# A change to a kernel

A Trainium2 kernel in raw Bass for eight cores. Each change is traced through the code before it is run; then its result is given, and at the end why.

## The inputs

From the reference program:

~~~python
D_MODEL = 1024
BATCH = 8
SEQ = 8192
DEPTH = 2
DEC_BATCH = 8
DEC_SEQ = 64
PAST_LEN = 4096
CHUNK = 64
N_AB_LAYERS = (DEPTH + 1) // 2
N_C_LAYERS = DEPTH // 2
D_REC = D_MODEL // 2
REC_HEADS = 8
REC_BLOCK = D_REC // REC_HEADS
REC_CONV = 4
LRU_C = 8.0
D_CONV = D_MODEL // 2
CONV_WIDTH = 31
N_HEADS = 16
N_KV = 4
GROUP = N_HEADS // N_KV
HEAD_DIM = 64
WINDOW = 128
WIN_CHUNKS = WINDOW // CHUNK
D_FF = ((8 * D_MODEL // 3 + 255) // 256) * 256
ALPHA = (2 * DEPTH) ** 0.25
BETA = (8 * DEPTH) ** -0.25
LN_EPS = 1e-5
NEG_INF = -1e30
D_IN_AB = 2 * D_REC + 2 * D_CONV
D_Q = N_HEADS * HEAD_DIM
D_KV = N_KV * HEAD_DIM
kernel_name = 'hybrid_rglru_conformer_swa_step'
def setup_inputs(seed: int = 0) -> dict:
    key = jax.random.key(seed)
    ks = iter(jax.random.split(key, 40))
    def nrm(shape, scale):
        return scale * jax.random.normal(next(ks), shape, jnp.float32)
    win_rows = min(WINDOW, PAST_LEN)
    ua = jax.random.uniform(next(ks), (N_AB_LAYERS, D_REC), jnp.float32, 0.9, 0.999)
    sig = ua ** (1.0 / LRU_C)
    rec_lambda = jnp.log(sig) - jnp.log1p(-sig)
    w_qk = nrm((N_C_LAYERS, D_MODEL, D_Q + D_KV), D_MODEL ** -0.5)
    w_v = nrm((N_C_LAYERS, D_MODEL, D_KV), BETA * D_MODEL ** -0.5)
    return {
        'x_prompt': nrm((BATCH, SEQ, D_MODEL), 1.0),
        'x_sample': nrm((DEC_BATCH, DEC_SEQ, D_MODEL), 1.0),
        'state_rec_h': nrm((N_AB_LAYERS, DEC_BATCH, D_REC), 0.5),
        'state_rec_conv': nrm((N_AB_LAYERS, DEC_BATCH, REC_CONV - 1, D_REC), 1.0),
        'state_cf_conv': nrm((N_AB_LAYERS, DEC_BATCH, CONV_WIDTH - 1, D_CONV), 1.0),
        'cache_k': nrm((N_C_LAYERS, DEC_BATCH, win_rows, N_KV, HEAD_DIM), 1.0),
        'cache_v': nrm((N_C_LAYERS, DEC_BATCH, win_rows, N_KV, HEAD_DIM), BETA),
        'w_in_ab': nrm((N_AB_LAYERS, D_MODEL, D_IN_AB), D_MODEL ** -0.5),
        'rec_conv_w': nrm((N_AB_LAYERS, REC_CONV, D_REC), REC_CONV ** -0.5),
        'rec_conv_b': nrm((N_AB_LAYERS, D_REC), 0.02),
        'rec_gate_a_w': nrm((N_AB_LAYERS, REC_HEADS, REC_BLOCK, REC_BLOCK), REC_BLOCK ** -0.5),
        'rec_gate_a_b': nrm((N_AB_LAYERS, D_REC), 0.02),
        'rec_gate_x_w': nrm((N_AB_LAYERS, REC_HEADS, REC_BLOCK, REC_BLOCK), REC_BLOCK ** -0.5),
        'rec_gate_x_b': nrm((N_AB_LAYERS, D_REC), 0.02),
        'rec_lambda': rec_lambda,
        'cf_conv_w': nrm((N_AB_LAYERS, CONV_WIDTH, D_CONV), CONV_WIDTH ** -0.5),
        'cf_conv_b': nrm((N_AB_LAYERS, D_CONV), 0.02),
        'cf_norm_g': 1.0 + nrm((N_AB_LAYERS, D_CONV), 0.02),
        'cf_norm_b': nrm((N_AB_LAYERS, D_CONV), 0.02),
        'w_out_ab': nrm((N_AB_LAYERS, D_REC + D_CONV, D_MODEL), BETA * (D_REC + D_CONV) ** -0.5),
        'w_qkv': jnp.concatenate([w_qk, w_v], axis=-1),
        'attn_sinks': nrm((N_C_LAYERS, N_HEADS), 0.5),
        'w_out_c': nrm((N_C_LAYERS, D_Q, D_MODEL), BETA * D_Q ** -0.5),
        'ln_mix_g': 1.0 + nrm((DEPTH, D_MODEL), 0.02),
        'ln_mix_b': nrm((DEPTH, D_MODEL), 0.02),
        'w_ff_gate': nrm((DEPTH, D_MODEL, D_FF), BETA * D_MODEL ** -0.5),
        'w_ff_up': nrm((DEPTH, D_MODEL, D_FF), BETA * D_MODEL ** -0.5),
        'w_ff_down': nrm((DEPTH, D_FF, D_MODEL), BETA * D_FF ** -0.5),
        'ln_ff_g': 1.0 + nrm((DEPTH, D_MODEL), 0.02),
        'ln_ff_b': nrm((DEPTH, D_MODEL), 0.02),
    }
~~~

## The kernel

This version passes the check below. Parts that the changes do not touch are left out, as marked.

~~~python
import contextlib
import numpy as np
import concourse.bass as bass
import concourse.mybir as mybir
from concourse.bass_utils import run_bass_kernel_spmd
F32 = mybir.dt.float32
BF16 = mybir.dt.bfloat16
AF = mybir.ActivationFunctionType
ALU = mybir.AluOpType
AX = mybir.AxisListType
D = 1024
SEQ = 8192
NCORE = 8
DEC = 64
# ... lines 15 to 22 left out
SB_BASE = 16512
# ... lines 24 to 33 left out
C_RCW, C_RCB, C_GAB, C_GXB, C_LAM, C_CFB, C_CFG, C_CFBE, C_LNG, C_LNB = 0, 16, 20, 24, 28, 32, 36, 40, 44, 76
NCOL = 108
class Op:
    __slots__ = ("eng", "fn", "waits", "semkey", "seq", "needs_inc", "value", "is_dma")
class Prog:
# ... lines 39 to 49 left out
    def region(self, ap):
# ... lines 51 to 63 left out
        p1 = p0 + pat[0][1]
# ... lines 65 to 89 left out
    def _deps(self, op, reads, writes):
        deps = []
        for kind, aps in (("w", writes), ("r", reads)):
            for ap in aps:
                key, p0, p1, lo, hi = self.region(ap)
# ... lines 95 to 121 left out
    def _add_waits(self, op, deps):
        w = self.waited[op.eng]
        for rop, kind in deps:
# ... lines 125 to 133 left out
            op.waits.append(rop)
# ... lines 135 to 145 left out
    def dma(self, q, sem, fn, reads=(), writes=()):
        if self.dry:
            return None
        o = Op()
        o.eng, o.fn, o.waits, o.semkey, o.is_dma = q, fn, [], "dma:" + sem, True
        o.seq = self.semseq.get(sem, 0)
        self.semseq[sem] = o.seq + 1
        o.needs_inc, o.value = True, 16 * (o.seq + 1)
        deps = self._deps(o, reads, writes)
        prev = self.lastdma.get(sem)
        if prev is not None:
            deps.append((prev, "raw"))
        self.lastdma[sem] = o
        self._add_waits(o, deps)
        self.ops[q].append(o)
        return o
    def wait_all(self, eng, oplist):
# ... lines 163 to 169 left out
        self.ops[eng].append(o)
    def emit(self):
# ... lines 172 to 180 left out
        with contextlib.ExitStack() as es:
            sems = {}
            for e in self.ENGS:
                sems[e] = es.enter_context(nc.semaphore("s_" + e))
            for s in self.semseq:
                sems["dma:" + s] = es.enter_context(nc.semaphore("d_" + s))
            block = es.enter_context(nc.Block())
            def run(ename):
                def body(eng):
                    for o in self.ops[ename]:
                        for w in o.waits:
                            eng.wait_ge(sems[w.semkey], w.value)
                        if o.fn is None:
# ... lines 194 to 204 left out
            block.sync(run("sp"))
class Clock:
    def __init__(self):
        self.now = 0.0
# ... lines 209 to 211 left out
    def at(self, dt, fn, tag=None):
        self.due.append((self.now + dt, self.n, tag, fn))
        self.n += 1
# ... lines 215 to 224 left out
    def adv(self, dt):
        self.now += dt
        if self.depth == 0:
            self._run(lambda d: d[0] <= self.now)
    def flush(self, tag=None):
        assert self.depth == 0
        tags = [d for d in self.due if tag is None or d[2] == tag]
        if tags:
            last = max(d[0] for d in tags)
            self._run(lambda d: d[0] <= last)
            if any(tag is None or d[2] == tag for d in self.due):
# ... lines 236 to 238 left out
def _build(n_tiles, seq, order):
    nc = bass.Bass("TRN2", target_bir_lowering=False)
    P = Prog(nc, dry=order is None)
    ck = Clock()
    def din(name, shape, dt=F32):
        return nc.dram_tensor(name, list(shape), dt, kind="ExternalInput").ap()
    def dout(name, shape, dt=F32):
        return nc.dram_tensor(name, list(shape), dt, kind="ExternalOutput").ap()
    x_d = din("x", [seq, D])
    xs_d = din("xs", [DEC, D])
# ... lines 249 to 252 left out
    ones_d = din("ones", [128, 128])
    dist_d = din("dist", [128, 256])
    pcol_d = din("pcol", [128, NCOL])
    lntab_d = din("lntab", [4, 128, 2 * D])
    gates_d = din("gates", [128, 8 * 128])
    sinkb_d = din("sinkb", [128, NHEAD])
    st_rc_d = din("st_rc", [128, 12])
# ... lines 260 to 263 left out
    ck_d = din("ck", [128, 256])
    cv_d = din("cv", [128, 256])
    y_d = dout("y", [seq, D])
    ys_d = dout("ys", [DEC, D])
# ... lines 268 to 273 left out
    roc_d = nc.dram_tensor("roc_d", [n_tiles + 1, 128, 8 * 512], BF16, kind="Internal").ap()
    cur = [SB_BASE]
    def sb(name, shape, dt):
        esz = mybir.dt.size(dt)
        n = 1
        for s in shape[1:]:
            n *= s
        off = (cur[0] + 63) // 64 * 64
        cur[0] = off + n * esz
        assert cur[0] <= SB_END, (name, cur[0])
        t = nc.alloc_sbuf_tensor_at(name, list(shape), dt, offset=off)
        P.sbuf_addr[t.name] = off
        return t
# ... lines 287 to 289 left out
    pcol = sb("pcolt", [128, NCOL], F32)
    hcol = sb("hcolt", [128, 8], F32)
    sinkb = sb("sinkbt", [128, NHEAD], F32)
    negsink = sb("negsink", [128, NHEAD], F32)
    cpv = sb("cpv", [128, 8], F32)
    epsb = sb("epsb", [128, 1], F32)
    oneb = sb("oneb", [128, 1], F32)
    sm = sb("sm", [128, 256], F32)
# ... lines 298 to 316 stand in the diff
    s_hT = sb("s_hT", [128, NJ, DEC], BF16)
    s_qT = sb("s_qT", [128, 8, DEC], BF16)
    s_kT = sb("s_kT", [128, 2, 128 + DEC], BF16)
    s_vb = sb("s_vb", [128, 2, 256], BF16)
    s_sg = sb("s_sg", [128, 2, DEC], F32)
    cur[0] = BASE
# ... lines 323 to 340 stand in the diff
        o.gy = sb(tag + "gy", [128, 4, n], F32)
        xc = [sb(f"{tag}xc{c}", [128, n], F32) for c in range(3)]
        o.xc = [xc[c % 3] for c in range(4)]
        if n == 512:
            o.rr = [sb(f"{tag}rr{c}", [128, n], F32) for c in range(4)]
            o.ii = [sb(f"{tag}ii{c}", [128, n], F32) for c in range(4)]
        else:
            o.rr = [dist[:, c * n:(c + 1) * n] for c in range(4)]
            o.ii = [sm[:, c * n:(c + 1) * n] for c in range(4)]
# ... lines 350 to 363 stand in the diff
            self.ids, self.i = list(ids), 0
        def next(self):
            b = ps[self.ids[self.i % len(self.ids)]]
            self.i += 1
            return b
    def mm(out, lhsT, rhs, start, stop):
        P.op("pe", lambda e: e.matmul(out, lhsT, rhs, start=start, stop=stop), [lhsT, rhs], [out], start=start)
    def tr(out, in_, n):
        idn = ident[0:n, 0:n]
        P.op("pe", lambda e: e.transpose(out, in_, idn), [in_, idn], [out])
# ... lines 374 to 376 left out
    def act(out, in_, func, bias=None, scale=None, accum=None):
        rd = [in_]
        kw = {}
        if bias is not None:
            kw["bias"] = bias
            if not isinstance(bias, float):
                rd.append(bias)
        if scale is not None:
            kw["scale"] = scale
            if not isinstance(scale, float):
                rd.append(scale)
        wr = [out]
        if accum is not None:
            kw["accum_out"] = accum
            wr.append(accum)
        P.op("act", lambda e: e.activation(out, in_, func, **kw), rd, wr)
    def tt_op(eng, out, a, b, op):
        P.op(eng, lambda e: e.tensor_tensor(out, a, b, op), [a, b], [out])
    def ts_op(eng, out, a, s1, s2, op0, op1=None):
        rd = [a] + [s for s in (s1, s2) if s is not None and not isinstance(s, float)]
        if op1 is None:
            P.op(eng, lambda e: e.tensor_scalar(out, a, s1, None, op0), rd, [out])
        else:
            P.op(eng, lambda e: e.tensor_scalar(out, a, s1, s2, op0, op1), rd, [out])
    def stt(out, a, s, b, op0, op1):
        rd = [a, b] + ([] if isinstance(s, float) else [s])
        P.op("dve", lambda e: e.scalar_tensor_tensor(out, a, s, b, op0, op1), rd, [out])
    def recip(ap):
        P.op("dve", lambda e: e.reciprocal(ap, ap), [ap], [ap])
    def cp(eng, out, in_):
        if eng == "act":
            act(out, in_, AF.Copy)
        else:
            P.op(eng, lambda e: e.tensor_copy(out, in_), [in_], [out])
    def mset(ap, v):
        P.op("pool", lambda e: e.memset(ap, v), [], [ap])
    def dma(q, sem, out, in_):
        return P.dma(q, sem, lambda e: e.dma_start(out=out, in_=in_), [in_], [out])
# ... lines 415 to 418 left out
    def pump():
        if order is None:
            return
        base = min([len(seq_rec)] + list(held.values()))
        lim = min(base + RING - 1, len(order) - 1)
        while nload[0] <= lim:
            g = nload[0]
            dma("sp", f"ring{g % RING}", ring[g % RING][:, :], tape16[order[g]])
            nload[0] += 1
    def take(pids):
        p0 = len(seq_rec)
        for i, pid in enumerate(pids):
            held[pid] = p0 + i
            seq_rec.append(pid)
        if order is None:
            while nload[0] < len(seq_rec):
                g = nload[0]
                dma("sp", f"ring{g % RING}", ring[g % RING][:, :], tape16[seq_rec[g]])
                nload[0] += 1
        else:
            assert order[p0:p0 + len(pids)] == list(pids)
            assert len(seq_rec) - min(held.values()) <= RING
            pump()
        return [ring[(p0 + i) % RING] for i in range(len(pids))]
    def drop(pid):
        del held[pid]
        pump()
    dma("sp", "c0", pcol[:, :], pcol_d)
    dma("sp", "c1", ident[:, :], ident_d)
    for nb in range(4):
        dma("pool", f"x{nb}", axnb[nb][:, :], x_d[nb * 128:(nb + 1) * 128, :])
    for i in range(4):
        dma("pool", f"w{i}", win[:, i, :], res32[i])
# ... lines 452 to 465 stand in the diff
            dma("pool", f"v{i}", toep[:, i, :], toep32[i])
        ts_op("dve", win[:, 2, :], win[:, 2, :], 0.5, None, ALU.mult)
        ts_op("dve", negsink[:, :], sinkb[:, :], -1.0, None, ALU.mult)
        ts_op("dve", hcol[:, :], pcol[:, C_GAB:C_GAB + 8], 0.5, None, ALU.mult)
        lam = pcol[:, C_LAM:C_LAM + 4]
        s_abs, s_y, s_z, s_z2, s_p, s_m = (sm[:, 4 * i:4 * i + 4] for i in range(6))
        ts_op("dve", s_m, lam, -1.0, None, ALU.mult)
        tt_op("dve", s_abs, lam, s_m, ALU.max)
        act(s_y, s_abs, AF.Exp, scale=-1.0)
        ts_op("dve", s_z, s_y, 2.0, None, ALU.add)
        recip(s_z)
        tt_op("dve", s_z, s_z, s_y, ALU.mult)
        tt_op("dve", s_z2, s_z, s_z, ALU.mult)
        ts_op("dve", s_p, s_z2, 1.0 / 9.0, 1.0 / 7.0, ALU.mult, ALU.add)
        for cst in (1.0 / 5.0, 1.0 / 3.0, 1.0):
            tt_op("dve", s_p, s_p, s_z2, ALU.mult)
            ts_op("dve", s_p, s_p, cst, None, ALU.add)
        tt_op("dve", s_p, s_p, s_z, ALU.mult)
        ts_op("dve", s_m, s_m, 0.0, None, ALU.max)
        stt(s_p, s_p, 2.0, s_m, ALU.mult, ALU.add)
        ts_op("dve", cpv[:, 0:4], s_p, -4.0, None, ALU.mult)
        ts_op("dve", cpv[:, 4:8], s_p, -8.0, None, ALU.mult)
    nconv = [0]
    def convert(n):
        for _ in range(n):
# ... lines 491 to 494 left out
            dma("pool", f"cv{i % 12}", tape16[i], tape32[i])
    def x_load(ab, nb, src):
        pt = min(ab.n, 128)
        dma("pool", f"x{nb}", axnb[nb][0:pt, :], src[nb * 128:nb * 128 + pt, :])
    def x_tr(ab, nb, banks):
        pt = min(ab.n, 128)
        tbb = banks.next()[:, :].bitcast(BF16)
        for kc in range(8):
            trb(tbb[:, kc * 128:kc * 128 + pt], axnb[nb][0:pt, kc * 128:(kc + 1) * 128], pt)
        cp("dve" if nb % 2 else "act", ab.xT[:, :, nb * 128:nb * 128 + pt],
           tbb[:, :].rearrange("p (c q) -> p c q", q=128)[:, :, 0:pt])
    def dtr(out, in_):
        P.op("dve", lambda e: e.transpose(out, in_), [in_], [out])
    def head(ab, t, is_last, oi, banks):
# ... lines 509 to 530 stand in the diff
            for kc in range(8):
                mm(b2[:, 0:n], wv[2][:, kc, c * 128:(c + 1) * 128], ab.xT[:, kc, 0:n], kc == 0, kc == 7)
            act(sg[:, 0:n], b1[:, 0:n], AF.Tanh, scale=0.5)
            stt(gt[:, 0:n], sg[:, 0:n], 1.0, b2[:, 0:n], ALU.add, ALU.mult)
            if is_last:
                stt(ab.g32[:, c, :], sg[:, n - 30:n], 1.0, b2[:, n - 30:n], ALU.add, ALU.mult)
            dtr(ab.gT[:, c, 1:1 + nbl, :].rearrange("p b c -> p (b c)"), gt[:, 0:n])
        def gates(c):
            b1, b2 = banks.next(), banks.next()
            mm(b1[:, 0:n], gatesb[:, c, :], ab.xcb[c][:, 0:n], True, True)
            mm(b2[:, 0:n], gatesb[:, 4 + c, :], ab.xcb[c][:, 0:n], True, True)
            rr, ii, a2 = ab.rr[c], ab.ii[c], ab.a2[c]
            act(rr[:, 0:n], b1[:, 0:n], AF.Tanh, bias=hcol[:, c:c + 1], scale=0.5)
            act(ii[:, 0:n], b2[:, 0:n], AF.Tanh, bias=hcol[:, 4 + c:5 + c], scale=0.5)
            act(a2[:, 0:n], rr[:, 0:n], AF.Exp, bias=cpv[:, 4 + c:5 + c], scale=cpv[:, 4 + c:5 + c])
            act(rr[:, 0:n], rr[:, 0:n], AF.Exp, bias=cpv[:, c:c + 1], scale=cpv[:, c:c + 1])
            ts_op("pool", a2[:, 0:n], a2[:, 0:n], 1.0, 0.0, ALU.min, ALU.max)
            stt(ii[:, 0:n], ii[:, 0:n], 1.0, ab.xc[c][:, 0:n], ALU.add, ALU.mult)
        def yr(c):
            b = banks.next()
            for kc in range(8):
                mm(b[:, 0:n], wv[3][:, kc, c * 128:(c + 1) * 128], ab.xT[:, kc, 0:n], kc == 0, kc == 7)
            act(ab.gy[:, c, 0:n], b[:, 0:n], AF.Gelu_apprx_tanh)
        def root(c):
            act(ab.a2[c][:, 0:n], ab.a2[c][:, 0:n], AF.Sqrt, bias=oneb[:, :], scale=-1.0)
        def rec(c):
            rr, ii, a2 = ab.rr[c], ab.ii[c], ab.a2[c]
            stt(a2[:, 0:n], ii[:, 0:n], 0.5, a2[:, 0:n], ALU.mult, ALU.mult)
            hi_, da_, du_, h0_ = ii[:, 0:n], rr[:, 0:n], a2[:, 0:n], ab.h[:, c:c + 1]
            P.op("dve", lambda e, hi_=hi_, da_=da_, du_=du_, h0_=h0_: e.tensor_tensor_scan(hi_, da_, du_, h0_, ALU.mult, ALU.add),
                 [da_, du_, h0_], [hi_])
            cp("dve", ab.h[:, c:c + 1], ii[:, n - 1:n])
            tt_op("pool", rob[:, c, 0:n], ii[:, 0:n], ab.gy[:, c, 0:n], ALU.mult)
        def conv(c):
            v = toep[:, c, :].rearrange("p (h g n) -> p h g n", h=2, n=128)
            b = banks.next()
            for g in range(32):
                o_ = b[:, g * nbl:(g + 1) * nbl]
                mm(o_, v[:, 0, g, :], ab.gT[:, c, 1:1 + nbl, g], True, False)
# ... lines 570 to 583 stand in the diff
            tt_op("dve", var, mean, mean, ALU.mult)
            stt(var, s2[:, 0:n], 1.0 / 512.0, var, ALU.mult, ALU.subtract)
        def varroot():
            act(var, var, AF.Sqrt, bias=epsb[:, :])
# ... lines 588 to 612 stand in the diff
            for c in range(4):
                tr(b[0:30, c * 128:(c + 1) * 128], ab.g32[:, c, 0:30], 128)
            cp("dve", outb[2][0:30, :], b[0:30, :])
            final_ops.append(dma("sp", "so2", ocf_d[oi], outb[2][0:30, :]))
        J.ab, J.t = ab, t
        J.xr, J.glu, J.gates, J.yr, J.root, J.rec, J.conv, J.stats = xr, glu, gates, yr, root, rec, conv, stats
        J.moments, J.varroot, J.norm, J.silu, J.store_ro, J.outs = moments, varroot, norm, silu, store_ro, outs
        J.is_last = is_last
        return J
    def ctx_of(t, n, oi):
        o = Obj()
        o.t, o.n, o.oi = t, n, oi
        o.pt = min(n, 128)
        o.nb = (n + 127) // 128
# ... lines 627 to 636 left out
    def ln_stats(cx, nb, pb, slot):
        pt = cx.pt
        for half in range(2):
            xs_ = cx.res[0:pt, nb, half * 512:(half + 1) * 512]
            stt(xs_, xs_, ALPHA, pb[half][0:pt, :], ALU.mult, ALU.add)
        for half in range(2):
            o_ = smv[0:pt, slot, 6 * half:6 + 6 * half]
            i_ = cx.res[0:pt, nb, half * 512:(half + 1) * 512]
            P.op("dve", lambda e, o_=o_, i_=i_: e.bn_stats(o_, i_), [i_], [o_])
        stat, mv = smv[0:pt, slot, 0:12], smv[0:pt, slot, 12:14]
        P.op("dve", lambda e: e.bn_aggr(mv, stat), [stat], [mv])
    xnb_no = [0]
    ln_busy = [0.0]
    def ln_tail(cx, blocks, slot, li, tab, dst, tag, ydst):
        pt, k = cx.pt, len(blocks)
        rs, nmr = smv[0:pt, slot:slot + k, 14:15], smv[0:pt, slot:slot + k, 15:16]
        def s1():
# ... lines 654 to 661 stand in the diff
            rs1, nmr1 = smv[0:pt, slot + i, 14:15], smv[0:pt, slot + i, 15:16]
            xb_ = xnb[xnb_no[0] % 2]
            xnb_no[0] += 1
            def s2(nb=nb, row=row, rs1=rs1, nmr1=nmr1, xb_=xb_):
                if ydst is None:
                    act(xb_[0:pt, :], row, AF.Identity, bias=nmr1, scale=rs1)
                    ts_op("pool", row, row, rs1, nmr1, ALU.mult, ALU.add)
                    tt_op("pool", row, row, tab[0:pt, 0:D], ALU.mult)
                    tt_op("pool", row, row, tab[0:pt, D:2 * D], ALU.add)
                else:
                    act(row, row, AF.Identity, bias=nmr1, scale=rs1)
                    tt_op("pool", row, row, tab[0:pt, 0:D], ALU.mult)
                    tt_op("pool", row, row, tab[0:pt, D:2 * D], ALU.add)
                    final_ops.append(dma("pool", f"yo{nb}" if cx.n == 512 else "yos", ydst[nb * 128:nb * 128 + pt, :], row))
                if nb == cx.nb - 1 and cx.next_tab is not None:
                    dma("pool", "lnt%d" % cx.next_tab[0], lnt[cx.next_tab[0]][:, :], lntab_d[cx.next_tab[1]])
            def s3(nb=nb, xb_=xb_):
                gcol = pcol[:, C_LNG + 8 * li:C_LNG + 8 * li + 8]
                bcol = pcol[:, C_LNB + 8 * li:C_LNB + 8 * li + 8]
                tbb = lnbanks.next()[:, :].bitcast(BF16)
                for kc in range(8):
                    trb(tbb[:, kc * 128:kc * 128 + pt], xb_[0:pt, kc * 128:(kc + 1) * 128], pt)
                ck.adv(0.45)
                for kc in range(8):
                    o_ = dst[:, kc, nb * 128:nb * 128 + pt]
                    i_ = tbb[:, kc * 128:kc * 128 + pt]
                    if kc < 6:
# ... lines 689 to 697 stand in the diff
        batch = li % 2 == 0
        last_cx, last_nb = cxs[-1], cxs[-1].nb - 1
        for cx in cxs:
            yd = None if ydst is None else ydst(cx)
            base = ln_slots(cx.nb)
            for nb in range(cx.nb):
                pt = cx.pt
                pb = [dbanks.next(), dbanks.next()]
                fin = cx is last_cx and nb == last_nb
                for k in range(nk):
                    for half in range(2):
                        mm(pb[half][0:pt, :], src(cx, k)[:, nb * 128:nb * 128 + pt], wrhs(slots, k, half), k == 0, k == nk - 1)
                    if k % 4 == 3 or k == nk - 1:
                        ck.adv(0.216 * 2 * (k % 4 + 1))
# ... lines 712 to 714 left out
                ln_stats(cx, nb, pb, base + nb)
                if not batch:
                    ln_tail(cx, [nb], base + nb, li, lnt[tabs], dst(cx), tag, yd)
            if batch:
                ln_tail(cx, list(range(cx.nb)), base, li, lnt[tabs], dst(cx), tag, yd)
    def proj_out(cxs, base, src, li, tabs, dst, tag):
        pids = list(range(base, base + 4))
# ... lines 722 to 727 left out
    def ffn_gu(cxs, layer, src, tanh):
        pg = PC_GU0 if layer == 0 else PC_GU1
        for j in range(NJ):
# ... lines 731 to 733 left out
            for cx in cxs:
# ... lines 735 to 741 left out
                s_ = sgt[j % 2][:, 0:n] if n == 512 else cx.sg[:, j % 2, :]
                for kc in range(8):
                    mm(og, v[:, 0, kc, :], src(cx)[:, kc, 0:n], kc == 0, kc == 7)
                if n == 512:
                    ck.adv(1.73)
                    if tanh:
                        act(s_, og, AF.Tanh, scale=0.5)
                        stt(s_, s_, 1.0, og, ALU.add, ALU.mult)
                    else:
                        act(s_, og, AF.Silu)
                for kc in range(8):
                    mm(ou, v[:, 1, kc, :], src(cx)[:, kc, 0:n], kc == 0, kc == 7)
                ck.adv(1.73 if n == 512 else 0.5)
                if n != 512:
                    if tanh:
                        act(s_, og, AF.Tanh, scale=0.5)
                        stt(s_, s_, 1.0, og, ALU.add, ALU.mult)
                    else:
                        act(s_, og, AF.Silu)
                if tanh:
                    stt(cx.hT[:, j, 0:n], ou, 0.5, s_, ALU.mult, ALU.mult)
                else:
                    tt_op("dve", cx.hT[:, j, 0:n], s_, ou, ALU.mult)
            drop(pg + j)
    def ffn_down(cxs, layer, tabs, dst, tag, ydst=None):
        pd = PC_WD0 if layer == 0 else PC_WD1
        pids = list(range(pd, pd + 11))
# ... lines 769 to 774 left out
    def qkv(cxs, src):
        for q2 in range(4):
            v = take([PC_Q + q2])[0][:, :].rearrange("p (k n) -> p k n", n=256)
            for cx in cxs:
                for c2 in range(2):
                    b = dbanks.next()
                    for kc in range(8):
                        mm(b[:, 0:cx.n], v[:, kc, c2 * 128:(c2 + 1) * 128], src(cx)[:, kc, 0:cx.n], kc == 0, kc == 7)
                    ck.adv(1.73 if cx.n == 512 else 0.3)
                    act(cx.qT[:, q2 * 2 + c2, 0:cx.n], b[:, 0:cx.n], AF.Identity, scale=0.125)
# ... lines 785 to 787 left out
        for cx in cxs:
            for c in range(2):
                b = dbanks.next()
                for kc in range(8):
                    mm(b[:, 0:cx.n], v[:, kc, c * 128:(c + 1) * 128], src(cx)[:, kc, 0:cx.n], kc == 0, kc == 7)
                ck.adv(1.73 if cx.n == 512 else 0.3)
                cp("dve", cx.kT[:, c, 128:128 + cx.n], b[:, 0:cx.n])
        for cx in cxs:
            for nb in range(cx.nb):
                pt = cx.pt
                b = dbanks.next()
                need_k = cx.last and nb == cx.nb - 1
                for kc in range(8):
                    mm(b[0:pt, 256:512], src(cx)[:, kc, nb * 128:nb * 128 + pt], v2[:, kc, :], kc == 0, kc == 7)
                if need_k:
                    for kc in range(8):
                        mm(b[0:pt, 0:256], src(cx)[:, kc, nb * 128:nb * 128 + pt], v[:, kc, :], kc == 0, kc == 7)
                ck.adv(0.9)
                act(cx.vbuf[0:pt, 1 + nb, :], b[0:pt, 256:512], AF.Copy)
                if need_k:
                    kvo = sgt[0]
                    cp("dve", kvo[0:pt, :], b[0:pt, :])
                    r0 = 128 - pt
                    final_ops.append(dma("sp", "so3", ok_d[cx.oi][r0:128, :], kvo[0:pt, 0:256]))
                    final_ops.append(dma("sp", "so4", ov_d[cx.oi][r0:128, :], kvo[0:pt, 256:512]))
        drop(PC_KV)
        drop(PC_KV + 1)
    sbanks, tbanks, obank = Banks([4, 5]), Banks([6]), ps[7]
    unit_no = [0]
# ... lines 817 to 824 stand in the diff
        blocks = [(qb * 128, 128, qb), (qb * 128 + 128, QN, qb + 1)]
        d0 = 0
        if cx.first and qb == 0:
            blocks = blocks[1:]
            d0 = 128
        ks = blocks[0][0]
        nk = sum(b[1] for b in blocks)
        mx = smA[0:QN, par, 0:8]
# ... lines 833 to 835 left out
        def s_job(hp):
            bb = [sbanks.next(), sbanks.next()]
            for hh in range(2):
                pr = slice(hh * 64, hh * 64 + 64)
                mm(bb[hh][0:QN, 0:nk], cx.qT[pr, 4 * hg + hp, qb * 128:qb * 128 + QN], cx.kT[pr, hg, ks:ks + nk], True, True)
            ck.adv(0.12)
            for hh in range(2):
                l = hh * 4 + hp
                stt(sbb[0:QN, l, 0:nk], dist[0:QN, d0:d0 + nk], -SLOPES[hg * 8 + l], bb[hh][0:QN, 0:nk], ALU.mult, ALU.add)
        def m_job():
            sin_ = sbb[0:QN, :, 0:nk]
            P.op("dve", lambda e: e.tensor_reduce(mx, sin_, AX.X, ALU.max), [sin_], [mx])
            stt(negm, mx, -1.0, negsink[0:QN, hg * 8:hg * 8 + 8], ALU.mult, ALU.min)
            tt_op("dve", se, negm, sinkb[0:QN, hg * 8:hg * 8 + 8], ALU.add)
        def e_job(hp):
            if hp == 0:
                act(se, se, AF.Exp)
            for l in (hp, hp + 4):
                act(pbf[0:QN, l, 0:nk], sbb[0:QN, l, 0:nk], AF.Exp, bias=smA[0:QN, par, 8 + l:9 + l],
                    accum=smA[0:QN, par, 24 + l:25 + l])
        def r_job():
            tt_op("dve", se, se, rsum, ALU.add)
            recip(se)
        def t_job(h2):
# ... lines 860 to 864 left out
            ck.adv(0.45)
            full = all(b[1] == 128 for b in blocks) and QN == 128 and len(blocks) == 2
            if full:
                cp("act", pT[h2][:, :, :].rearrange("p a q -> p (a q)"), tb[:, :])
            else:
                tv = tb[:, :].rearrange("p (i b q) -> p i b q", b=2, q=128)
                pv = pT[h2][:, :, :].rearrange("p (i b) q -> p i b q", b=2)
                for bi, (kcol, kn, vblk) in enumerate(blocks):
                    cp("act", pv[0:kn, :, bi, 0:QN], tv[0:kn, :, bi, 0:QN])
        def v_job(h2):
            for i, l in enumerate((2 * h2, 2 * h2 + 4, 2 * h2 + 1, 2 * h2 + 5)):
                kv = 2 * hg + l // 4
                for bi, (kcol, kn, vblk) in enumerate(blocks):
                    mm(obank[0:QN, l * 64:(l + 1) * 64], pT[h2][0:kn, 2 * i + bi, 0:QN],
                       cx.vbuf[0:kn, vblk, kv * 64:kv * 64 + 64], bi == 0, bi == len(blocks) - 1)
            ck.adv(0.25)
        def o_job():
            rden = se.unsqueeze(2).broadcast_to([QN, 8, 64])
            tt_op("dve", otok[0:QN, hg * 512:(hg + 1) * 512].rearrange("p (h d) -> p h d", d=64),
                  obank[0:QN, :].rearrange("p (h d) -> p h d", d=64), rden, ALU.mult)
        def x_job():
            tb = tbanks.next()[:, :].bitcast(BF16)
            for oc in range(8):
# ... lines 888 to 898 stand in the diff
    def x_src(i):
# ... lines 900 to 963 stand in the diff
        cx.res = resb[t % 3]
        cx.xz, cx.xy, cx.hT, cx.qT, cx.kT, cx.vbuf = xTb[0], xTb[1], hT, qT, kT, vbuf
        cx.first, cx.last = t == 0, t == n_tiles - 1
        cxs.append(cx)
    cs = ctx_of(n_tiles, DEC, 1)
    cs.first, cs.last = False, True
    cs.res, cs.xz, cs.xy, cs.hT, cs.qT, cs.kT, cs.vbuf, cs.sg = s_res, s_xz, s_xy, s_hT, s_qT, s_kT, s_vb, s_sg
    ride = min(2, n_tiles - 1)
    def group(t):
        return [cxs[t]] + ([cs] if t == ride else [])
    def load_res(t):
        for nb in range(4):
            dma("sp", f"r{nb}", cxs[t].res[:, nb, :], x_d[t * 512 + nb * 128:t * 512 + (nb + 1) * 128, :])
        if t == ride:
            dma("sp", "c2", cs.res[0:DEC, 0, :], xs_d)
    def load_roc(t):
        dma("sp", "rl", qT[:, :, :].rearrange("p c n -> p (c n)"), roc_d[t])
        if t == ride:
            dma("sp", "c3", cs.qT[:, :, :], roc_d[n_tiles].rearrange("p (c n) -> p c n", n=512)[:, :, 0:DEC])
# ... lines 983 to 985 left out
        for cx in g:
            cx.next_tab = None
        g[-1].next_tab = nt
    def projA(t):
        g = group(t)
        tabs_next(g, (0, 1))
        proj_out(g, PC_WOUT, lambda c, k: c.qT[:, k, :], 0, 0, xz, f"a{t}")
    def projC(t):
        g = group(t)
        tabs_next(g, None if t == n_tiles - 2 else (1, 3))
        proj_out(g, PC_WOC, lambda c, k: c.qT[:, k, :], 2, 1, xz, f"c{t}")
    def down0(t):
        g = group(t)
        tabs_next(g, (0, 0) if t < n_tiles - 1 else None)
        ffn_down(g, 0, 0, xy, f"f{t}")
    def down1(t):
        g = group(t)
        tabs_next(g, (1, 2) if t < n_tiles - 2 else None)
        ffn_down(g, 1, 1, lambda c: None, f"y{t}", lambda c: ys_d if c.oi else y_d[c.t * 512:(c.t + 1) * 512, :])
    def gu0(t):
        ck.flush(f"a{t}")
        ffn_gu(group(t), 0, xz, True)
    def gu1(t, tanh=False):
        ck.flush(f"c{t}")
        ffn_gu(group(t), 1, xz, tanh)
    def qkv_(t):
        ck.flush(f"f{t}")
        qkv(group(t), xy)
    def att(t):
        attention(group(t), 10.5, f"at{t}")
    def kv_shift():
        cp("pool", kT[:, :, 0:128], kT[:, :, 512:640])
        cp("pool", vbuf[:, 0, :], vbuf[:, 4, :])
    dma("sp", "c2", dist[:, :], dist_d)
    dma("pool", "lnt0", lnt[0][:, :], lntab_d[0])
    load_roc(0)
    load_res(0)
    dma("pool", "lnt1", lnt[1][:, :], lntab_d[2])
    mset(kT[:, :, 0:128], 0.0)
    mset(vbuf[:, 0, :], 0.0)
    dma("pool", "sk", cs.kT[:, :, 0:128], st_kT_d.rearrange("p (c k) -> p c k", k=128))
    dma("pool", "sv", cs.vbuf[:, 0, :], st_v_d)
    final_ops.append(dma("sp", "so5", ok_d[1][0:64, :], ck_d[64:128, :]))
    final_ops.append(dma("sp", "so6", ov_d[1][0:64, :], cv_d[64:128, :]))
# ... lines 1030 to 1036 left out
    end = n_tiles - 1
    for t in range(end):
        att(t)
        gu0(t + 1)
        ck.flush(f"at{t}")
        if t > 0:
            ck.flush(f"y{t - 1}")
# ... lines 1044 to 1054 left out
        else:
# ... lines 1056 to 1061 left out
            ck.flush(f"at{t + 1}")
# ... lines 1063 to 1066 left out
    ck.flush()
    P.wait_all("sp", final_ops + list(P.lastdma.values()))
    P.wait_all("act", final_ops)
    if order is not None:
        P.emit()
    return nc, seq_rec
def build_program(n_tiles=SEQ // 512, seq=SEQ):
    _, order = _build(n_tiles, seq, None)
    nc, order2 = _build(n_tiles, seq, list(order))
    assert order2 == order
    return nc
def _pieces(inp):
    f = np.float32
    tape = np.zeros((NPIECE, 128, PIECE), f)
    res = np.zeros((4, 128, 4096), f)
# ... lines 1082 to 1085 left out
    for g, c0 in enumerate((0, 1536, 1024, 512)):
        res[g] = kmajor(w_in, c0, 512).reshape(128, 4096)
# ... lines 1088 to 1122 left out
def _shared_inputs(inp):
# ... lines 1124 to 1136 left out
    pcol = np.zeros((128, NCOL), f)
# ... lines 1138 to 1163 left out
def _core_inputs(inp, b, seq):
# ... lines 1165 to 1175 left out
    ck = inp["cache_k"][0, b]
# ... lines 1177 to 1183 left out
def run(inp, ncores=NCORE, seq=SEQ):
# ... lines 1185 to 1195 left out
    res = run_bass_kernel_spmd(nc, in_maps, core_ids=list(range(ncores)))
# ... lines 1197 to 1211 left out
~~~

## The check

Each version is built for the chip and then run in the instruction-level simulator with its race detector on. The run must end, and the outputs must be finite and agree with the reference within bounds. A version can fail by a data race, a semaphore race, a deadlock, NaN or inf, wrong values, a read of memory that it has not written, or a refusal by the build. The simulator fills memory that was never written with NaN and refuses most reads of bytes that still belong to an earlier tile.

## Change 1, to the kernel above

~~~diff
--- before.py
+++ after.py
@@ -298,19 +298,21 @@
     smA = sb("smA", [128, 2, 32], F32)
     BASE = cur[0]
     ring = [sb(f"ring{s}", [128, PIECE], BF16) for s in range(RING)]
-    resb = [sb(f"res{i}", [128, 4, D], F32) for i in range(3)]
+    TOEP = cur[0]
+    resb = [sb("res0", [128, 4, D], F32)]
     xTb = [sb(f"xT{i}", [128, 8, 512], BF16) for i in range(2)]
+    qT = sb("qT", [128, 8, 512], BF16)
+    lnt = [sb(f"lnt{i}", [128, 2 * D], F32) for i in range(2)]
+    xnb = [sb(f"xnb{i}", [128, D], BF16) for i in range(2)]
+    sgt = [sb(f"sgt{i}", [128, 512], F32) for i in range(2)]
     hT = sb("hT", [128, NJ, 512], BF16)
-    qT = sb("qT", [128, 8, 512], BF16)
+    resb += [sb(f"res{i}", [128, 4, D], F32) for i in (1, 2)]
     kT = sb("kT", [128, 2, 640], BF16)
     vbuf = sb("vbuf", [128, 5, 256], BF16)
-    lnt = [sb(f"lnt{i}", [128, 2 * D], F32) for i in range(2)]
     sbb = sb("sbb", [128, 8, 256], F32)
     pbf = sb("pbf", [128, 8, 256], BF16)
     pT = [sb(f"pT{i}", [128, 8, 128], BF16) for i in range(2)]
     otok = sb("otok", [128, D], BF16)
-    xnb = [sb(f"xnb{i}", [128, D], BF16) for i in range(2)]
-    sgt = [sb(f"sgt{i}", [128, 512], F32) for i in range(2)]
     s_res = sb("s_res", [128, 1, D], F32)
     s_xz = sb("s_xz", [128, 8, DEC], BF16)
     s_xy = sb("s_xy", [128, 8, DEC], BF16)
@@ -323,18 +325,24 @@
     win = sb("win", [128, 4, 4096], BF16)
     axT = sb("axT", [128, 8, 512], BF16)
     axnb = [sb(f"axnb{i}", [128, D], BF16) for i in range(4)]
-    asg = [sb(f"asg{i}", [128, 512], F32) for i in range(2)]
+    assert cur[0] <= TOEP
+    cur[0] = TOEP
     toep = sb("toep", [128, 4, 8192], BF16)
     gatesb = sb("gatesb", [128, 8, 128], BF16)
     ones = sb("onest", [128, 128], F32)
+    asg = sb("asg", [128, 512], F32)
     gtmp = sb("gtmp", [128, 512], BF16)
     rob = sb("rob", [128, 4, 512], BF16)
     cnb = sb("cnb", [128, 4, 512], BF16)
-    def abufs(tag, n, xT_):
+    sqb = sb("sqb", [128, 4, 512], F32)
+    ccb = [sb("ccb0", [128, 4, 512], F32)]
+    ALIAS = cur[0]
+    ccb.append(sb("ccb1", [128, 4, 512], F32))
+    def abufs(tag, n):
         o = Obj()
         o.n = n
-        o.xT = xT_ if xT_ is not None else sb(tag + "xT", [128, 8, n], BF16)
-        o.xr = sb(tag + "xr_buf", [128, 4, 3 + n], F32)
+        o.xr = [sb(f"{tag}xr{c}", [128, 3 + n], F32) for c in range(2)]
+        o.rh = sb(tag + "rh", [128, 4, 3], F32)
         o.gT = sb(tag + "gT", [128, 4, 1 + n // 32, 32], BF16)
         o.g32 = sb(tag + "g32", [128, 4, 30], F32)
         o.h = sb(tag + "hstate", [128, 4], F32)
@@ -350,14 +358,18 @@
         o.a2 = [sb(f"{tag}a2{c}", [128, n], F32) for c in range(4)]
         xcb = [sb(f"{tag}xcb{c}", [128, n], BF16) for c in range(3)]
         o.xcb = [xcb[c % 3] for c in range(4)]
-        o.cc = sb(tag + "cc", [128, 4, n], F32)
-        sq = sb(f"{tag}sq", [128, n], F32)
-        o.sq = [sq, sq]
         o.mean = sb(tag + "mean", [128, n], F32)
         o.var = sb(tag + "var", [128, n], F32)
         return o
-    AP_ = abufs("p_", 512, axT)
-    AS_ = abufs("s_", DEC, None)
+    AP_ = abufs("p_", 512)
+    AP_.xT = axT
+    P1_END = cur[0]
+    cur[0] = ALIAS
+    AS_ = abufs("s_", DEC)
+    AS_.xT = cnb[:, 0, :].rearrange("p (k n) -> p k n", n=DEC)
+    AS_.cc = sb("s_cc", [128, 4, DEC], F32)
+    assert cur[0] <= ALIAS + 8192
+    cur[0] = P1_END
     ps = [nc.alloc_psum_tensor(f"ps{i}", [128, 512], F32) for i in range(8)]
     class Banks:
         def __init__(self, ids):
@@ -452,14 +464,14 @@
         if i == 0:
             mset(epsb[:, :], LN_EPS)
             mset(oneb[:, :], 1.0)
-            mset(AP_.xr[:, :, 0:3], 0.0)
+            mset(AP_.rh[:, :, :], 0.0)
             mset(AP_.gT[:, :, 0, :], 0.0)
             mset(AP_.h[:, :], 0.0)
     cp("dve", identb[:, :], ident[:, :])
     def late_consts():
         dma("sp", "c3", sinkb[:, :], sinkb_d)
         dma("sp", "c4", ones[:, :], ones_d)
-        gst = AP_.cc[:, 0:2, :].rearrange("p a b -> p (a b)")
+        gst = ccb[0][:, 0:2, :].rearrange("p a b -> p (a b)")
         dma("sp", "c5", gst, gates_d)
         cp("pool", gatesb[:, :, :].rearrange("p a b -> p (a b)"), gst)
         for i in range(4):
@@ -509,22 +521,25 @@
         n, nbl = ab.n, ab.n // 32
         wv = [win[:, i, :].rearrange("p (k n) -> p k n", n=512) for i in range(4)]
         s1, s2 = ps[6], ps[7]
+        cc = ccb[max(0, t - 1) % 2] if n == 512 else ab.cc
         J = Obj()
         def xr(c):
             b = banks.next()
             for kc in range(8):
                 mm(b[:, 0:n], wv[0][:, kc, c * 128:(c + 1) * 128], ab.xT[:, kc, 0:n], kc == 0, kc == 7)
-            act(ab.xr[:, c, 3:3 + n], b[:, 0:n], AF.Copy)
+            xr_ = ab.xr[c % 2]
+            cp("dve", xr_[:, 0:3], ab.rh[:, c, :])
+            act(xr_[:, 3:3 + n], b[:, 0:n], AF.Copy)
             w = lambda k: pcol[:, C_RCW + 4 * c + k:C_RCW + 4 * c + k + 1]
             xc = ab.xc[c]
-            ts_op("dve", xc[:, 0:n], ab.xr[:, c, 0:n], w(0), pcol[:, C_RCB + c:C_RCB + c + 1], ALU.mult, ALU.add)
+            ts_op("dve", xc[:, 0:n], xr_[:, 0:n], w(0), pcol[:, C_RCB + c:C_RCB + c + 1], ALU.mult, ALU.add)
             for k in range(1, 4):
-                stt(xc[:, 0:n], ab.xr[:, c, k:k + n], w(k), xc[:, 0:n], ALU.mult, ALU.add)
+                stt(xc[:, 0:n], xr_[:, k:k + n], w(k), xc[:, 0:n], ALU.mult, ALU.add)
             cp("pool", ab.xcb[c][:, 0:n], xc[:, 0:n])
-            cp("pool", ab.xr[:, c, 0:3], ab.xr[:, c, n:n + 3])
+            cp("pool", ab.rh[:, c, :], xr_[:, n:n + 3])
         def glu(c):
             b1, b2 = banks.next(), banks.next()
-            sg = asg[c % 2]
+            sg = asg
             gt = gtmp
             for kc in range(8):
                 mm(b1[:, 0:n], wv[1][:, kc, c * 128:(c + 1) * 128], ab.xT[:, kc, 0:n], kc == 0, kc == 7)
@@ -570,14 +585,14 @@
                 mm(o_, v[:, 1, g, :], ab.gT[:, c, 0:nbl, g], False, True)
             if ab.n == 512:
                 cp("pool", ab.gT[:, c, 0, :], ab.gT[:, c, nbl, :])
-            cc_ = ab.cc[:, c, 0:n]
+            cc_ = cc[:, c, 0:n]
             dtr(cc_.rearrange("p (b t) -> p b t", t=32), b[:, 0:n].rearrange("p (g b) -> p b g", b=nbl))
             bcol = pcol[:, C_CFB + c:C_CFB + c + 1]
-            act(ab.sq[c % 2][:, 0:n], cc_, AF.Square, bias=bcol)
-            ts_op("pool", cc_, cc_, bcol, None, ALU.add)
+            act(sqb[:, c, 0:n], cc_, AF.Square, bias=bcol)
+            act(cc_, cc_, AF.Identity, bias=bcol)
         def stats(c):
-            mm(s1[:, 0:n], ones[:, :], ab.cc[:, c, 0:n], c == 0, c == 3)
-            mm(s2[:, 0:n], ones[:, :], ab.sq[c % 2][:, 0:n], c == 0, c == 3)
+            mm(s1[:, 0:n], ones[:, :], cc[:, c, 0:n], c == 0, c == 3)
+            mm(s2[:, 0:n], ones[:, :], sqb[:, c, 0:n], c == 0, c == 3)
         mean, var = ab.mean[:, 0:n], ab.var[:, 0:n]
         def moments():
             ts_op("dve", mean, s1[:, 0:n], 1.0 / 512.0, None, ALU.mult)
@@ -588,25 +603,25 @@
         def norm():
             recip(var)
             for c in range(4):
-                cc_ = ab.cc[:, c, 0:n]
+                cc_ = cc[:, c, 0:n]
                 tt_op("pool", cc_, cc_, mean, ALU.subtract)
                 tt_op("dve", cc_, cc_, var, ALU.mult)
         def silu():
             for c in range(4):
-                act(cnb[:, c, 0:n], ab.cc[:, c, 0:n], AF.Silu, bias=pcol[:, C_CFBE + c:C_CFBE + c + 1],
+                act(cnb[:, c, 0:n], cc[:, c, 0:n], AF.Silu, bias=pcol[:, C_CFBE + c:C_CFBE + c + 1],
                     scale=pcol[:, C_CFG + c:C_CFG + c + 1])
             dma("sp", "roc1", roc_d[t].rearrange("p (c n) -> p c n", n=512)[:, 4:8, 0:n], cnb[:, :, 0:n])
         def store_ro():
             dma("sp", "roc0", roc_d[t].rearrange("p (c n) -> p c n", n=512)[:, 0:4, 0:n], rob[:, :, 0:n])
         def outs():
-            outb = [AP_.mean, AP_.var, asg[0]] if oi == 0 else [AP_.cc[:, 0, :], AP_.cc[:, 1, :], AP_.cc[:, 2, :]]
+            outb = [AP_.a2[0], AP_.a2[1], AP_.a2[2]] if oi == 0 else [AP_.mean, AP_.var, sqb[:, 3, :]]
             b = banks.next()
             tr(b[0:4, 0:128], ab.h[:, 0:4], 128)
             cp("dve", outb[0][0:4, 0:128], b[0:4, 0:128])
             final_ops.append(dma("sp", "so0", oh_d[oi], outb[0][0:4, 0:128]))
             b = banks.next()
             for c in range(4):
-                tr(b[0:3, c * 128:(c + 1) * 128], ab.xr[:, c, 0:3], 128)
+                tr(b[0:3, c * 128:(c + 1) * 128], ab.rh[:, c, :], 128)
             cp("dve", outb[1][0:3, :], b[0:3, :])
             final_ops.append(dma("sp", "so1", orc_d[oi], outb[1][0:3, :]))
             b = banks.next()
@@ -654,8 +669,8 @@
             act(rs, smv[0:pt, slot:slot + k, 13:14], AF.Sqrt, bias=epsb[0:pt, :])
             recip(rs)
             stt(nmr, smv[0:pt, slot:slot + k, 12:13], -1.0, rs, ALU.mult, ALU.mult)
-        lead = max(3.3, ln_busy[0] - ck.now)
-        ln_busy[0] = ck.now + lead + 2.6 * k
+        lead = max(4.5, ln_busy[0] - ck.now)
+        ln_busy[0] = ck.now + lead + 3.0 * k
         ck.at(lead, s1, tag)
         for i, nb in enumerate(blocks):
             row = cx.res[0:pt, nb, :]
@@ -689,9 +704,9 @@
                         ts_op("dve", o_, i_, gcol[:, kc:kc + 1], bcol[:, kc:kc + 1], ALU.mult, ALU.add)
                     else:
                         act(o_, i_, AF.Identity, bias=bcol[:, kc:kc + 1], scale=gcol[:, kc:kc + 1])
-            ck.at(lead + 1.1 + 2.6 * i, s2, tag)
+            ck.at(lead + 2.5 + 3.0 * i, s2, tag)
             if ydst is None:
-                ck.at(lead + 3.4 + 2.6 * i, s3, tag)
+                ck.at(lead + 6.5 + 3.0 * i, s3, tag)
     dbanks = Banks([0, 1, 2, 3])
     def proj(cxs, pids, nk, src, wrhs, drops, li, tabs, dst, tag, ydst=None):
         slots = take(pids)
@@ -817,8 +832,8 @@
     def attention(cxs, period, tag):
         units = [(cx, qb, hg) for cx in cxs for qb in range(cx.nb) for hg in range(2)]
         for i, (cx, qb, hg) in enumerate(units):
-            attn_unit(cx, qb, hg, period * i, period / 11.0, tag)
-    def attn_unit(cx, qb, hg, t0, f, tag):
+            attn_unit(cx, qb, hg, period * i, period / 11.0, tag, i == len(units) - 1)
+    def attn_unit(cx, qb, hg, t0, f, tag, final):
         QN = cx.pt
         par = unit_no[0] % 2
         unit_no[0] += 1
@@ -888,11 +903,11 @@
                 trb(tb[:, oc * 128:oc * 128 + QN], otok[0:QN, oc * 128:(oc + 1) * 128], QN)
             ck.adv(0.45)
             cp("dve", cx.qT[:, :, qb * 128:qb * 128 + QN], tb[:, :].rearrange("p (c q) -> p c q", q=128)[:, :, 0:QN])
-        plan = [(0.0, s_job, 0), (1.4, s_job, 1), (2.8, s_job, 2), (4.2, s_job, 3), (4.6, m_job, None),
-                (8.6, e_job, 0), (9.4, e_job, 1), (10.2, e_job, 2), (11.0, e_job, 3), (12.0, t_job, 0),
-                (12.6, r_job, None), (13.8, t_job, 1), (14.2, v_job, 0), (16.0, v_job, 1), (16.5, o_job, None)]
+        plan = [(0.0, s_job, 0), (1.6, s_job, 1), (3.2, s_job, 2), (4.8, s_job, 3), (5.4, m_job, None),
+                (8.8, e_job, 0), (9.6, e_job, 1), (10.4, e_job, 2), (11.2, e_job, 3), (12.4, t_job, 0),
+                (12.6, r_job, None), (15.4, t_job, 1), (15.6, v_job, 0), (18.2, v_job, 1), (18.6, o_job, None)]
         if hg == 1:
-            plan.append((18.8, x_job, None))
+            plan.append((21.0 if final else 26.0, x_job, None))
         for dt, fn, a in plan:
             ck.at(t0 + dt * f, fn if a is None else (lambda fn=fn, a=a: fn(a)), tag)
     abank = Banks([0, 1, 2, 3, 4, 5])
@@ -900,64 +915,69 @@
         return xs_d if i == n_tiles else x_d[i * 512:(i + 1) * 512, :]
     late_consts()
     def sample_init():
-        dma("sp", "c2", AS_.xr[:, :, 0:3], st_rc_d.rearrange("p (c k) -> p c k", k=3))
+        dma("sp", "c2", AS_.rh[:, :, :], st_rc_d.rearrange("p (c k) -> p c k", k=3))
         dma("sp", "c3", AS_.h[:, :], st_h_d)
         dma("pool", "scf", gtmp[:, 0:128], st_cf_d)
         for c in range(4):
             dtr(AS_.gT[:, c, 0, :], gtmp[:, c * 32:(c + 1) * 32])
     per = -(-NPIECE // max(1, n_tiles - 1))
-    items = [head(AP_ if i < n_tiles else AS_, i, i >= n_tiles - 1, 0 if i < n_tiles else 1, abank)
-             for i in range(n_tiles + 1)]
+    order1 = [0, n_tiles] + list(range(1, n_tiles))
+    items = [head(AP_ if t < n_tiles else AS_, t, t >= n_tiles - 1, 0 if t < n_tiles else 1, abank) for t in order1]
     M = n_tiles + 1
     for nb in range(4):
         x_tr(AP_, nb, abank)
-    for i in range(M + 2):
+    for i in range(M + 1):
         cur_ = items[i] if i < M else None
-        p1 = items[i - 1] if 0 < i <= M else None
-        p2 = items[i - 2] if 1 < i else None
+        p1 = items[i - 1] if i > 0 else None
+        p2 = items[i - 2] if i > 1 else None
         nx = items[i + 1] if i + 1 < M else None
         if nx is not None:
             for nb in range(max(1, nx.ab.n // 128)):
-                x_load(nx.ab, nb, x_src(i + 1))
+                x_load(nx.ab, nb, x_src(nx.t))
         if i > 0:
             convert(per)
-        if i == n_tiles:
+        if i == 1:
             sample_init()
         if cur_:
             for c in range(3):
                 cur_.xr(c)
-        if p2:
-            p2.silu()
         for c in range(4):
             if p1:
                 p1.rec(c)
-                if c > 0:
-                    p1.stats(c - 1)
                 p1.conv(c)
             if cur_:
                 cur_.glu(c)
-            if cur_:
                 cur_.gates(c)
                 if c == 0:
                     cur_.xr(3)
+            if p2 and c == 1:
+                p2.norm()
         if p1:
             p1.store_ro()
-            p1.stats(3)
-            p1.moments()
         if cur_:
             for c in range(4):
                 cur_.yr(c)
-            if nx is not None:
-                for nb in range(max(1, nx.ab.n // 128)):
-                    x_tr(nx.ab, nb, abank)
+        else:
+            pump()
+        if p2:
+            p2.silu()
+        if nx is not None:
+            for nb in range(max(1, nx.ab.n // 128)):
+                x_tr(nx.ab, nb, abank)
+        if p1:
+            for c in range(4):
+                p1.stats(c)
+            p1.moments()
+        if cur_:
             for c in range(4):
                 cur_.root(c)
         if p1:
             p1.varroot()
-            p1.norm()
             if p1.is_last:
                 p1.outs()
     convert(NPIECE)
+    items[-1].norm()
+    items[-1].silu()
     cxs = []
     for t in range(n_tiles):
         cx = ctx_of(t, 512, 0)
~~~

### Trace

1. Inventory, in diff order.
- Phase 2 layout: `TOEP` marks the end of `ring`. `resb[1]` and `resb[2]`, `qT`, `lnt`, `xnb`, `sgt` change address.
- Phase 1 layout: `win`, `axT` and `axnb` must end by `TOEP`; the rest starts there. New: `sqb`, `ccb[0]`, `ccb[1]`, one `asg`, two `xr` buffers, a halo `rh`.
- Sample buffers: `AS_` lies over `ccb[1]`, and `AS_.xT` over `cnb[:, 0, :]`.
- `mset` of `rh`; the gates stage goes through `ccb[0]`.
- `head`: `cc` by parity, halo copies, conv bias on ACT, new staging in `outs`.
- `ln_tail` times, attention times, `x_job` time.
- Phase 1 loop: sample second, `norm` and `silu` one trip later, stats after the transposes, an early `pump()`.

2. Does the space fit? `SB_BASE` is 16512. The limit, `RING`, `PIECE` and lines 287-289 are not printed. The weight views need 2048 bf16 per piece (4096 B). `win`+`axT`+`axnb` take 32768+8192+8192 = 49152 B, twelve such pieces. The persistent part, if the unseen lines hold a 512 B and a 256 B identity and 1024 B of `dist`, ends at 20416, so twelve slots put `TOEP` at 69568. From there, 65536+2048+512+2048+1024+4096+4096+8192+8192+8192 = 103936 gives 173504. `AP_` with 64 B rounding: `xr` to 177728, `rh` 177792, `gT` 182144, `g32` and `h` 182720, `gy` 190912, `xc` 197056, `rr` and `ii` 213440, `a2` 221632, `xcb` 224704, `mean` and `var` 228800. The Trainium skill's SBUF page gives 224 KiB active, 229376 B. That leaves 576 B, under these assumed constants. The phase 2 total is only permuted: about 226240 B with twelve slots. Thirteen slots would have overflowed the old layout, so twelve is consistent. A residual risk stays on the unseen constants.

3. Does `AS_` fit in 8192 B? `xr` 640, `rh` 64, `gT` 4·3·32·2 = 768, `g32` 512, `h` 64, `gy` 1024, `xc` 768, `a2` 1024, `xcb` 384, `mean` and `var` 512, `cc` 1024: 6784 B. `assert cur[0] <= ALIAS + 8192` holds. The name `s_cc` and the `s_` names clash with none printed.

4. Sample lifetimes against `ccb[1]`. `order1` is 0, 16, 1, 2, ..., 15, so M = 17. Sample init is at i=1, before `cur_.xr(c)`; it writes `rh`, `h` and `gT[:, c, 0, :]`, the three states read first. At i=2 the sample is p1: rec, conv, stats, moments, outs. At i=3 it is p2: `norm` at c==1, then `silu`. Who writes `ccb[1]` first? Index `max(0, t-1) % 2` gives tile 0→0, 1→0, 2→1. Tile 2's conv comes at i=4, after the sample's silu. The alias is clean.

5. Tiles 0 and 1 share `ccb[0]`. Tile 0 conv is at i=1, its norm and silu at i=2; tile 1 conv is at i=3. From i=4 on, p1 and p2 are neighbours with different parity: i=10 has tile 8→1 and tile 7→0. At i=17, p1 is tile 15→0 and p2 is tile 14→1. After the loop `items[-1].norm()` and `.silu()` finish tile 15. All 17 items get silu exactly once.

6. `AS_.xT`: 8·64 = 512 elements equals `cnb[:, 0, :]`. It is written by `x_tr` at i=0 and read at i=1. The first silu into `cnb` is tile 0's at i=2. No overlap in program order.

7. Deferred `norm` needs mean and var to survive. p1's `moments()` comes after p2's norm in each trip. Does `outs` of the sample spoil them? It runs at the end of i=2 with `AP_.mean`, `AP_.var`, `sqb[:, 3, :]`; tile 0's norm ran at c==1 of that trip, and the sample's stats have read `sqb`. Tile 15's `outs` runs before its norm, but stages in `AP_.a2[0..2]`, which rec has already consumed; norm reads neither. That hazard was avoided.

8. Halo. `cp("dve", xr_[:, 0:3], ab.rh[:, c, :])` precedes the taps, and `cp("pool", ab.rh[:, c, :], xr_[:, n:n + 3])` keeps the last three inputs. Tile 0 reads zeros from the `mset`. With the sample between tiles 0 and 1, `AP_.rh`, `AP_.h` and `AP_.gT` are untouched by it. `xr[c % 2]` is rewritten at c+2, after its readers in program order. The output transposes take `rh`, shape [128,3], into 3 rows.

9. Conv: `act(sqb, cc_, Square, bias)` then `act(cc_, cc_, Identity, bias)` gives (c+b)² and c+b, as before. The activation computes func(scale·in+bias), and both operands are SBUF fp32. Each `sqb` column is read by stats before the next trip writes it. Stats use ps6 and ps7 in two separate banks with start at c==0; no other phase 1 group opens there, since `abank` covers 0-5.

10. rr, ii, a2: within one c, `p1.rec(c)` stands before `cur_.gates(c)`, and yr follows every rec, so the shared buffers are read first. `xc[3]` equals `xc[0]`; `xr(3)` follows `gates(0)`.

11. Early `pump()` at i=17: it writes `ring`, over `win`, `axT` and `axnb`, none of them used after i=16. The pieces come from `tape16`; `per` is ceil(NPIECE/15) and `convert(per)` has run 17 times, so every source is written. In the dry pass `pump` returns, and it does not touch `seq_rec`, so the order assertion stays. `nload` continues from there in `take`.

12. Attention order, in plan units with period 11. `sbb`: the next `s_job(0)` at 11.0 writes heads 0 and 4, read at 8.8; `s_job(1)` at 12.6 follows the read at 9.6. `pbf`: next `e_job(0)` at 19.8, after `t_job(1)` at 15.4. `pT[0]`: 12.4, read 15.6, rewritten 23.4. `pT[1]`: 15.4, read 18.2. `obank`: o_job 18.6, next v_job 26.6. `otok`: x_job at 26.0 could meet the next unit's o_job. That one is at 11+18.6 = 29.6, so x_job reads first; the final one at 21.0 follows its o_job at 18.6.

13. LN order: `xnb` alternates. s3 of block i is at lead+6.5+3i, and s2 of block i+2 at lead+8.5+3i, so the read is first. Across calls `ln_busy` advances 3.0·k, which keeps the same gap. Is `cx.next_tab` read too late? Tags a, f and c are flushed in `gu0`, `qkv_` and `gu1`, before that context's next `tabs_next`. The y lines 1044-1066 are partly unseen; `ck.flush(f"y{t - 1}")` is printed.

14. Ordering between engines: every new access passes through `P.op` or `P.dma` with its operands listed, and `region` is fed by `P.sbuf_addr[t.name] = off`, so aliases should be seen by address; its body is left out. Waits only point backwards in one emission order, so no cycle arises. DMAs on one semaphore are chained through `lastdma`, as the DMA page's warning on shared semaphores demands.

15. Weighing: no fault found. The riskiest new access is `AS_` over `ccb[1]`, closed by `cc = ccb[max(0, t - 1) % 2]` with the sample as second item. The main doubt is the tight space sum with unseen constants. The forecast is a pass.

Verdict before the run: it passes the check (chance of passing: 85 in 100).

### Result

The version passed the check.

## Why change 1 passed

A near version read memory that it had not written, or went out of bounds:

~~~text
RuntimeError: Attempt to read data for sbuf tensor s_cc_157 (id: 120) accessed memory that's potentially conflicting with
  - ccb1_110 (line 284, 
~~~

From that version to this one:

~~~diff
--- before.py
+++ after.py
@@ -522,5 +522,5 @@
         wv = [win[:, i, :].rearrange("p (k n) -> p k n", n=512) for i in range(4)]
         s1, s2 = ps[6], ps[7]
-        cc = ccb[t % 2] if n == 512 else ab.cc
+        cc = ccb[max(0, t - 1) % 2] if n == 512 else ab.cc
         J = Obj()
         def xr(c):
~~~

The easiest place to break is the sample's `s_cc`, which lies inside `ccb[1]` from `ALIAS`. With `order1` starting 0, 16, 1, 2, the sample is `p2` in trip i=3 while tile 1 is `p1`.

In that trip `p1.conv(0)` and `p1.conv(1)` come before `p2.norm()`, and `p1.conv(2)` and `p1.conv(3)` come before `p2.silu()`. By the printed shapes `s_cc` takes bytes 5760 to 6784 of the alias area, which fall in columns 2 and 3 of `ccb[1]` (4096 to 8192).

The near version's `ccb[t % 2]` sends tile 1 to `ccb[1]`. Its last two convs then overwrite the sample's values before silu reads them. The message names that pair, a read of `s_cc_157` against `ccb1_110`; the reading instruction is likely the one in `silu`.

The passing line `ccb[max(0, t - 1) % 2]` puts tiles 0 and 1 both in `ccb[0]`. That is safe because the sample stands between them: tile 0 is normalised and read by silu at i=2, before tile 1's conv at i=3. Tile 2 is the first to write `ccb[1]`, at i=4, after the sample's silu.

The deciding rule, that where waits only point backwards in one emission order an aliased buffer's last read must precede its next owner's first write in program order, comes from the code's layout and the message. A wait that only points backwards in the emission order cannot mend a wrong program order. Behaviour on the chip: not run.

The trace in hindsight. The forecast was right. Steps 4 and 5 decided it, with the parities 0→0, 1→0, 2→1 and the sample's silu at i=3.

Step 1 is false in "`norm` and `silu` one trip later": silu already ran on `p2`; only norm moved a trip, while silu moved within its trip. Nothing later rested on this.

Step 2 rested on assumed lines for `RING`, the identities and the start at 20416. The pass settles that the build accepts the space, not the 576 B figure. Step 14 rested on the left-out body of `region`; the near version's message shows the simulator catching this alias, and says nothing of `region`. Step 11 took `convert` partly on trust, and the pass is consistent with it.

To carry over. When a small item's buffers are laid over one half of a double buffer and its last read comes after the newer item's writes in the same trip, list trip by trip which tile writes that half, and check the parity against the new item order.
